# A change to a kernel

A Trainium2 kernel in raw Bass. Each change is traced through the code before it is run; then its result is given, and at the end why.

## The inputs

From the reference program:

~~~python
D_MODEL = 1024
BATCH = 1
SEQ = 256
DEPTH = 2
CONV_DIM = 512
CONV_WIDTH = 3
NSA_HEADS = 8
NSA_GROUPS = 2
HEADS_PER_GROUP = NSA_HEADS // NSA_GROUPS
HEAD_DIM = 64
ROT_DIM = HEAD_DIM // 4
ROPE_THETA = 500000.0
CMP_BLOCK = 32
CMP_STRIDE = 16
CMP_HIDDEN = 256
SLC_BLOCK = 64
N_SELECT = 16
WINDOW = 512
MEM_LEN = 256
MEM_HEADS = 4
MEM_HEAD_DIM = 128
D_FF = 2816
Q_BLOCK = 128
EPS = 1e-6
NEG = -1e30
BIG = 1e30
SPLIT_SIZES = (CONV_DIM, CONV_DIM, CONV_DIM, NSA_HEADS * HEAD_DIM, 6 * NSA_GROUPS * HEAD_DIM, 3 * NSA_HEADS, MEM_HEADS * MEM_HEAD_DIM, 3 * D_MODEL)
MIX_IN = 3 * CONV_DIM + NSA_HEADS * HEAD_DIM + 6 * NSA_GROUPS * HEAD_DIM + 3 * NSA_HEADS + MEM_HEADS * MEM_HEAD_DIM + 3 * D_MODEL
RMS_EPS = 1e-6
SSD_HEAD_DIM = 64
SSD_D_INNER = D_MODEL
SSD_HEADS = SSD_D_INNER // SSD_HEAD_DIM
SSD_GROUPS = 4
SSD_D_STATE = 128
SSD_CONV = 4
SSD_CHUNK = 256
SSD_CONV_DIM = SSD_D_INNER + 2 * SSD_GROUPS * SSD_D_STATE
DIL_HEAD_DIM = 64
DIL_HEADS_PER_GROUP = 8
def setup_inputs(seed=0):
    out = dict(first_inputs(seed))
    for name, value in second_inputs(seed + 1).items():
        if name != "x":
            out[name + "_2"] = value
    return out
def setup_inputs(seed=0):
    import zlib
    import numpy as np
    out = dict(_drawn_inputs(seed))
    spreads = {}
    factors = {'mem_norm': 6.194,
     'cmp_pos_k': 8.0,
     'cmp_k_b1': 31.362,
     'cmp_v_b1': 8.0,
     'even_conv_b_2': 8.0,
     'even_ssd_norm_w_2': 2.826,
     'even_q_norm_2': 8.0,
     'even_k_norm_2': 8.0,
     'odd_norm_w_2': 8.0,
     'odd_q_norm_2': 8.0,
     'odd_k_norm_2': 8.0}
    for name, (base, spread) in spreads.items():
        noise = np.random.default_rng([zlib.crc32(name.encode()), seed]).standard_normal(out[name].shape)
        drawn = base * np.exp(spread * noise) if base else spread * noise
        out[name] = jnp.asarray(drawn.astype(out[name].dtype))
    for name, factor in factors.items():
        out[name] = (out[name] * factor).astype(out[name].dtype)
    return out
~~~

## The kernel

This version passes the check below. Parts that the changes do not touch are left out, as marked.

~~~python
from contextlib import ExitStack
import concourse.bass as bass
import numpy as np
from concourse import mybir
F32 = mybir.dt.float32
F32R = mybir.dt.float32r
I32 = mybir.dt.int32
ALU = mybir.AluOpType
ACT = mybir.ActivationFunctionType
AX = mybir.AxisListType
P = 128
SEQ, NT = 256, 2
D, KD = 1024, 8
DEPTH = 2
FF = 2816
FT = FF // P
# ... lines 17 to 28 left out
CHUNK, SLOTS = 3072, 4
# ... lines 30 to 33 left out
FFN_CHUNKS, A_CHUNKS, B_CHUNKS, C_CHUNKS, D_CHUNKS = FT, 8, 1, 3, 4
# ... lines 35 to 45 left out
LAYER_CHUNKS = AT_FFN2 + FFN_CHUNKS
EVEN_IN, EVEN_OUT = 22, 4
ODD_B, ODD_A, ODD_OUT = 8, 3, 3
AT_EA = DEPTH * LAYER_CHUNKS
AT_EO = AT_EA + EVEN_IN
AT_OB = AT_EO + EVEN_OUT
AT_OA = AT_OB + ODD_B
AT_OO = AT_OA + ODD_A
CHUNKS = AT_OO + ODD_OUT
# ... lines 55 to 61 stand in the diff
U_OUT, U_EO, U_OO = (3 * at for at in (AT_OUT, AT_EO, AT_OO))
N_OUT, N_EO, N_OO = KD, 12, 8
N_BRANCH = 12
N_FFN, N_A, N_B, N_GATE, N_OB, N_OA = 3 * FT, 24, 3, 24, 24, 8
EARLY_GATES = 4
AB_UNITS = [*range(U_A, U_A + N_A), *range(U_B, U_B + N_B)]
# ... lines 68 to 75 stand in the diff
    def tiles(kind, some):
        return [(kind, t) for t in some]
    order = block(0) + tiles("xbc", range(0, 5)) + block(1) + tiles("xbc", range(5, 10)) + block(2)
# ... lines 79 to 83 left out
EVEN_AT = {name: n for n, name in enumerate(EVEN_ORDER)}
N_EVEN = len(EVEN_ORDER)
TAIL_SPLIT = [*range(U_EVEN, U_EVEN + N_EVEN), *range(U_EO, U_EO + N_EO), *range(U_OB, U_OB + N_OB),
# ... lines 87 to 92 left out
assert 3 * LAYER_CHUNKS % HIGHS == 0 and U_B % HIGHS <= HIGHS - N_B
PLACES = 4
def place(u):
    for kind, first, n in (("gate", U_GATE, N_GATE), ("branch", U_BRANCH, N_BRANCH)):
        if first <= u < first + n:
# ... lines 98 to 103 stand in the diff
        return ("ring", u - U_OO - 2) if u - U_OO >= 4 else ("odd_out", u - U_OO)
    return "ring", u % HIGHS
def held_before(u):
# ... lines 107 to 129 stand in the diff
    [n for f in range(CF) for n in (("u", f), ("cg", f), ("bg", f))]
    + [("q", a) for a in range(4)] + [("kslc", 0), ("kwin", 0)]
    + [("kc", 0), ("vc", 0)] + [("qm", h) for h in range(4)]
)
ROPED = [("q", a) for a in range(4)] + [("kslc", 0), ("kwin", 0)]
MIX_UNITS = [("mem", h, 0) for h in range(4)] + [("nsa", a, branch) for a in range(4) for branch in range(2)]
EVEN_UNITS = [("dil", h, 0) for h in range(8)]
ODD_UNITS = [("moba", p, 0) for p in range(MOBA_H // 2)]
# ... lines 138 to 144 left out
def gates_at(s):
    first = EARLY_GATES + 2 * min(s, 8) + max(min(s, len(MIX_UNITS)) - 8, 0)
    return range(first, first + (2 if s < 8 else 1 if s < len(MIX_UNITS) else 0))
class Jobs:
    def __init__(self):
        self.turn = dict.fromkeys(BANKS, 0)
        self.count = [0] * 8
        self.number = {}
    def add(self, ring, *name):
        at = FIRST_BANK[ring] + self.turn[ring] % BANKS[ring]
# ... lines 155 to 159 left out
    def norm(self, name):
        for i in range(NT):
            for half in range(2):
                self.add("T", "norm", name, i, half)
# ... lines 164 to 195 left out
    for kind, at in MIX_TILES:
        j.add("G", kind, at)
    for kind, at in ROPED:
# ... lines 199 to 258 left out
FRONT = Jobs()
FRONT.norm("mem")
LAYER, TAIL = layer_jobs(), tail_jobs()
# ... lines 262 to 276 left out
    at, found = 0, {}
# ... lines 278 to 281 left out
def build(nc, weights, par, par2, const, posts, x_in, mem_in, pos_in, out):
    ctx = ExitStack()
    with ctx:
# ... lines 285 to 293 left out
        full = [sem(f"full{b}") for b in range(8)]
        free = [sem(f"free{b}") for b in range(8)]
        lay = [0]
        class Job:
            def __init__(self, *name, plus=0):
                part = FRONT if name in FRONT.number else LAYER if name in LAYER.number else TAIL
                self.at, n = part.number[name]
                self.bank = psum[:, self.at, :]
                before = 0 if part is FRONT else lay[0] * LAYER.count[self.at] + FRONT.count[self.at]
                self.round = before + n + plus
                self.full, self.free = full[self.at], free[self.at]
            def wait_empty(self, eng):
                eng.wait_ge(self.free, self.round + 1)
            def wait_full(self, eng):
                eng.wait_ge(self.full, self.round + 1)
            def wait_emptied(self, eng):
                eng.wait_ge(self.free, self.round + 2)
# ... lines 311 to 313 left out
        class Split:
            def __init__(self, u, it=0):
# ... lines 316 to 323 stand in the diff
                before, rounds = ((DEPTH * len(LAYER_SPLIT), 0) if tail else
                                  (lay[0] * len(LAYER_SPLIT), lay[0] * (LAYER_CHUNKS // SLOTS)))
                before = before + it * (3 * SLOTS)
                self.slot, part = u // 3 % SLOTS, slice(u % 3 * UNIT, (u % 3 + 1) * UNIT)
                self.arrived = 16 * (rounds + it + (u // 3 // SLOTS + 1))
                self.room = before + (free_at + HIGHS)
                self.count = before + (n + 1)
# ... lines 331 to 337 stand in the diff
            eng.wait_ge(h_room, unit.room)
            eng.activation(unit.high, unit.raw, ACT.Copy).then_inc(h_ready, 1)
        def low_part(eng, u, it=0):
            unit = Split(u, it)
            eng.wait_ge(h_ready, unit.count)
            eng.tensor_tensor(unit.low, unit.raw, unit.high.bitcast(F32), ALU.subtract).then_inc(l_ready, 1)
        def input_low(eng, k, i, half):
            eng.wait_ge(nH_ready, 4 * (k - 1) + (2 * i + half + 1))
            ks = slice(4 * half, 4 * half + 4)
            eng.tensor_tensor(hL[:, i, ks, :], h_whole[:, i, ks, :], hH[:, i, ks, :].bitcast(F32), ALU.subtract)\
                .then_inc(nL_ready[i], 1)
# ... lines 349 to 352 left out
        ring, ring_r = two_names("ring", [P, SLOTS, CHUNK])
# ... lines 354 to 364 left out
        def A2(name):
            return p2[:, par2_at[name][0]:par2_at[name][1]]
        ident = C("ident")
        x = sb("x", [P, NT, D])
        xs, xs_r = two_names("xs", [P, NT, D])
# ... lines 370 to 373 left out
        ss, std, rstd = small[:, 2:4], small[:, 4:6], small[:, 6:8]
# ... lines 375 to 386 left out
        REGION = 22700
        region, region_r = two_names("region", [P, REGION])
# ... lines 389 to 402 left out
        at_y = r1.at
        yconvT, ynsaT, ymemT = r1.take(CF, SEQ), r1.take(4, SEQ), r1.take(4, SEQ)
        hmT = region[:, r1.at - 8 * SEQ:r1.at].rearrange("p (k t) -> p k t", k=KD)
        at_q = r1.at
# ... lines 407 to 412 left out
        at_mk = r1.at
# ... lines 414 to 418 left out
        at_h = r1.at
# ... lines 420 to 451 left out
        H_ring = region_r[:, 0:HIGHS * UNIT]
        highs = [H_ring[:, s * UNIT:(s + 1) * UNIT] for s in range(HIGHS)]
# ... lines 454 to 458 left out
        gate_highs = [region_r[:, at_h:at_h + UNIT], region_r[:, at_h + UNIT:at_h + 2 * UNIT],
                      act_r[:, :, :, :].rearrange("p a b t -> p (a b t)"),
                      region_r[:, at_q:at_q + UNIT]]
        def tiles_of(ap, n):
            return ap.rearrange("p (k t) -> p k t", k=n)
        mergedH = tiles_of(PTs_r[:, :, :].rearrange("p u n -> p (u n)")[:, 0:KD * SEQ], KD)
        mergedL = tiles_of(region_r[:, at_q:at_q + KD * SEQ], KD)
# ... lines 466 to 471 stand in the diff
        even_highs = [region_r[:, at_xtok:at_xtok + UNIT], region_r[:, at_xtok + UNIT:at_xtok + 2 * UNIT],
                      hH_buffer[:, 0:UNIT], hH_buffer[:, UNIT:2 * UNIT], None, None, None,
                      region_r[:, at_yt:at_yt + UNIT], region_r[:, at_yt + UNIT:at_yt + 2 * UNIT]]
        even_highs += [region_r[:, at_qk + n * UNIT:at_qk + (n + 1) * UNIT] for n in (3, 4, 5)]
        oddH = tiles_of(gpost_r[:, :, :].rearrange("p s n -> p (s n)"), KD)
        oddL = tiles_of(region_r[:, at_qk:at_qk + KD * SEQ], KD)
        odd_highs = [region_r[:, at_qk + n * UNIT:at_qk + (n + 1) * UNIT] for n in (3, 4, 5, 2)]
        yH = region_r[:, at_mk:at_mk + 12 * SEQ].rearrange("p (k t) -> p k t", k=12)
        yL = region_r[:, at_y:at_y + 12 * SEQ].rearrange("p (k t) -> p k t", k=12)
        y_whole = region[:, at_y:at_y + 12 * SEQ].rearrange("p (k t) -> p k t", k=12)
        branch_highs = [buffer[:, half * UNIT:(half + 1) * UNIT]
                        for buffer in (hH_buffer, xs_r[:, :, :].rearrange("p i n -> p (i n)")) for half in range(2)]
# ... lines 484 to 489 stand in the diff
        h_room = sem("h_room")
        nH_ready, nL_ready = sem("nH_ready"), [sem(f"nL_ready{i}") for i in range(NT)]
        yH_ready, yL_ready = sem("yH_ready"), sem("yL_ready")
        g_steps = sem("g_steps")
# ... lines 494 to 497 left out
        ident_in, const_in, par_in, par2_in = (sem(n) for n in ("ident_in", "const_in", "par_in", "par2_in"))
        x_here, mem_here, pos_here = sem("x_here"), sem("mem_here"), sem("pos_here")
        x_ready = sem("x_ready")
        std_ready = sem("std_ready")
        root_ready = sem("root_ready")
        xs_ready = sem("xs_ready")
# ... lines 504 to 521 left out
        class Own:
# ... lines 523 to 528 left out
            def settle(self):
                self.eng.wait_ge(self.sem, self.before + lay[0] * self.per_layer + self.n)
# ... lines 531 to 534 left out
        def layers(eng, body, counter=None):
# ... lines 536 to 547 left out
        def repeat(eng, n, body):
            with eng.Fori(0, n) as index:
                body(index)
# ... lines 551 to 584 left out
        def _(sp):
            lay[0] = 0
            first = P + 1
            sp.dma_start(rope_out[:, 0, :].bitcast(I32), pos_in[0].partition_broadcast(P)).then_inc(pos_here, 16)
            sp.dma_start(cst[:, 0:first], const[:, 0:first]).then_inc(ident_in, 16)
# ... lines 590 to 592 left out
            for s in range(SLOTS):
                sp.dma_start(ring[:, s, :], weights[s]).then_inc(w_full[s], 16)
            sp.dma_start(cst[:, first:], const[:, first:]).then_inc(const_in, 16)
            sp.dma_start(p2[:, :], par2).then_inc(par2_in, 16)
            def round_of_slots(r):
                for s in range(SLOTS):
                    sp.wait_ge(w_used[s], r + (s == LAST_SLOT))
                    sp.dma_start(ring[:, s, :], weights[r * SLOTS + s]).then_inc(w_full[s], 16)
# ... lines 601 to 603 left out
            for i in range(NT):
                for half in range(2):
                    Job("odd_out", 2 * i + half).wait_emptied(sp)
# ... lines 607 to 609 left out
        def _(pool):
            lay[0] = 0
            def norm_low(k):
                for half in range(2):
                    input_low(pool, k, 0, half)
            def lows(units):
                for u in units:
                    low_part(pool, u)
            lows(range(U_FFN1, U_FFN1 + AHEAD))
            def body():
                for j, slot in enumerate((0, 1, 0)):
                    norm_low(1 + j + 3 * lay[0])
                    if j == 2:
                        low_part(pool, U_FFN2 + AHEAD_2)
                    pool.wait_ge(x_ready, 2 + 6 * lay[0] + (2 if j == 2 else 0))
                    pool.dma_start(gpost[:, slot, :], posts[3 * lay[0] + j].partition_broadcast(P))\
                        .then_inc(gp_full[slot], 16)
                    if j == 1:
                        pool.wait_ge(l_ready, Split(U_GATE).count - 1)
# ... lines 629 to 636 stand in the diff
            norm_low(8)
        @block.tensor
        def _(pe):
            lay[0] = 0
            used = []
            def mm(bank, lhsT, rhs, start, stop, signal=None):
                ins = pe.matmul(bank, lhsT, rhs, start=start, stop=stop)
                if signal is not None:
                    ins.then_inc(signal, 1)
                elif used:
                    ins.then_inc(used.pop(0), 1)
            def turn(bank, tile, signal=None):
                ins = pe.transpose(bank, tile, ident)
                if signal is not None:
                    ins.then_inc(signal, 1)
                elif used:
                    ins.then_inc(used.pop(0), 1)
# ... lines 654 to 660 left out
            def norm(name, k, tiles=range(NT)):
                for i in tiles:
                    pe.wait_ge(xs_ready, NT * k + i + 1)
                    for half in range(2):
                        job = Job("norm", name, i, half)
                        job.wait_empty(pe)
                        for kk in range(4):
                            f = 4 * half + kk
                            turn(job.bank[:, kk * P:(kk + 1) * P], xs[:, i, f * P:(f + 1) * P],
                                 job.full if kk == 3 else None)
# ... lines 671 to 680 left out
            def products(out, lhs, rhs, start, stop, signal=None):
                pairs = ((0, 0), (0, 1), (1, 0))
                for n, (a, b) in enumerate(pairs):
                    mm(out, lhs[a], rhs[b], start and n == 0, stop and n == 2, signal if n == 2 else None)
            def split_tile(job, half, u, signal, it=0):
                unit = Split(u, it)
                to = job.bank[:, half * SEQ:(half + 1) * SEQ].rearrange("p (i t) -> p i t", i=NT)
                pe.wait_ge(h_ready, unit.count)
# ... lines 689 to 692 left out
                pe.wait_ge(l_ready, unit.count)
# ... lines 694 to 700 left out
            def ffn(f, k):
# ... lines 702 to 705 left out
                outs = [Job(("ffn_out", f), j) for j in range(4)]
                def up(t, it=0):
                    job = Job("ff", f, t, plus=2 * it)
                    job.wait_empty(pe)
                    ua, ub = at + (3 * t - 1 if t else 0), at + (3 * t if t else 1)
                    split_tile(job, 0, ua, h_room, it)
                    if ua % 3 == 2:
                        used.append(w_used[ua // 3 % SLOTS])
                    split_tile(job, 1, ub, job.full, it)
                    used.append(h_room)
                def down(t, it=0, first=False, last=False):
                    Job("ff", f, t, plus=2 * it).wait_emptied(pe)
                    u = at + (3 * t + 4 if t < FT - 1 else 3 * t + 2)
                    unit = Split(u, it)
                    pe.wait_ge(l_ready, unit.count)
                    for j, out_job in enumerate(outs):
                        i, half = j // 2, j % 2
                        if first:
                            out_job.wait_empty(pe)
                        products(out_job.bank, [g[:, t % 2, i * P:(i + 1) * P] for g in (gH, gL)],
                                 [w[:, half * 512:(half + 1) * 512] for w in (unit.high, unit.low)],
                                 first, last, out_job.full if last else h_room if j == 3 else None)
                    if last:
                        used.extend((w_used[u // 3 % SLOTS], h_room))
                both = [Job("ff", f, i) for i in range(NT)]
                def rows(i, some):
                    for kk in some:
                        unit = Split(at + kk // 2)
                        if i == 0:
                            pe.wait_ge(l_ready, unit.count)
# ... lines 736 to 752 left out
                def first_down(i):
                    Job("gT", i).wait_emptied(pe)
                    unit = Split(at + 4)
                    pe.wait_ge(l_ready, unit.count)
                    for half in range(2):
                        outs[2 * i + half].wait_empty(pe)
                        products(outs[2 * i + half].bank, [g[:, 0, i * P:(i + 1) * P] for g in (gH, gL)],
                                 [w[:, half * 512:(half + 1) * 512] for w in (unit.high, unit.low)],
                                 True, False, h_room if i and half else None)
                if f == 0:
                    up(0)
                    up(1)
                    down(0, first=True)
                else:
                    rows(0, range(KD))
                    norm(("ffn", f), k, [1])
                    rows(1, range(0, 4))
                    turned(0)
                    rows(1, range(4, KD))
# ... lines 772 to 783 stand in the diff
                    jobs = [Job("S", tag, s, b) for b in range(2)]
                    for job in jobs:
                        job.wait_empty(pe)
                    for n in range(NT):
                        for b, job in enumerate(jobs):
                            mm(job.bank[:, n * P:P + n * SEQ], q_of(s, b)[:, n * P:(n + 1) * P],
                               k_of(s, b)[:, 0:(n + 1) * P], True, True, job.full if n else None)
# ... lines 791 to 825 left out
                def branch_outputs(s):
# ... lines 827 to 842 left out
                    for n, (o, v, p, first) in enumerate(todo):
                        last = n == len(todo) - 1
# ... lines 845 to 884 left out
            def mixer(k):
# ... lines 886 to 910 left out
                def rotated():
                    if turn_next:
# ... lines 913 to 916 left out
                        pe.matmul(job.bank[:, 0:SEQ], C("rotate"), rope_in[:, ROPED.index((kind, at)), :],
                                  start=True, stop=True).then_inc(job.full, 1)
# ... lines 919 to 925 left out
                pe.wait_ge(l_ready, Split(U_B + N_B - 1).count)
# ... lines 927 to 1016 left out
                for m in range(KD):
                    for b in range(3):
# ... lines 1019 to 1024 left out
                        pe.wait_ge(l_ready, unit.count)
# ... lines 1026 to 1043 left out
            def project_rows(name, first, k, parts, before, i, some):
                jobs = [Job(name, 2 * i + half) for half in range(2)]
                for n in some:
                    unit = Split(first + n)
                    if i == 0:
                        before(n)
                        pe.wait_ge(l_ready, unit.count)
# ... lines 1051 to 1061 left out
            def token_block(name, c, u, last, weave=lambda j: None):
                jobs = [Job(name, c, i) for i in range(NT)]
                for kk in range(KD):
                    unit = Split(u + kk // 2)
                    if kk % 2 == 0:
                        pe.wait_ge(l_ready, unit.count)
# ... lines 1068 to 1093 left out
            def body():
# ... lines 1095 to 1110 left out
            def first_rows(i, some):
                for kk in some:
                    u = even_unit("eb", 0, kk // 2)
                    unit, job = Split(u), Job("eb", 0, i)
                    if i == 0:
                        pe.wait_ge(l_ready, unit.count)
# ... lines 1117 to 1139 left out
            pe.wait_ge(l_ready, unit.count)
# ... lines 1141 to 1185 left out
            def last_rows(n):
                u = even_unit("eb", 10, n)
                unit = Split(u)
                pe.wait_ge(l_ready, unit.count)
# ... lines 1190 to 1201 left out
            outs = [Job("scan", j) for j in range(4)]
            for n in range(9):
# ... lines 1204 to 1214 left out
                if n >= 1:
                    pe.wait_ge(decay_done, n)
                    for hh in range(2):
# ... lines 1218 to 1223 left out
                        last = h % 8 == 7
# ... lines 1225 to 1268 left out
            last = len(ODD_UNITS) - 1
# ... lines 1270 to 1291 left out
        def _(act_):
            lay[0] = 0
            own = Own(act_, sem("act_own"), ACT_OWN)
            def table(func):
                own(act_.activation(small[:, 15:16], eps4, func))
            def norm(k, source=x, after=None, tiles=range(NT)):
                for i in tiles:
                    if after is not None:
                        for half in range(2):
                            Job(after, 2 * i + half).wait_emptied(act_)
                    elif source is x:
                        act_.wait_ge(x_ready, NT * (k - 1) + i + 1)
                    own(act_.activation(junk, source[:, i, :], ACT.Square, accum_out=ss[:, i:i + 1]))
                    own.settle()
                    act_.activation(std[:, i:i + 1], ss[:, i:i + 1], ACT.Sqrt, bias=eps, scale=1.0 / D)\
                        .then_inc(std_ready, 1)
            def scale_first(n):
                act_.wait_ge(root_ready, n)
                act_.activation(xs[:, 0, :], x[:, 0, :], ACT.Copy, scale=rstd[:, 0:1]).then_inc(xs_ready, 1)
            def post(name, weight, tiles=range(NT)):
                for i in tiles:
                    for half in range(2):
                        Job(name, 2 * i + half).wait_full(act_)
                    y = psum[:, 4 + 2 * i:6 + 2 * i, :].rearrange("p b n -> p (b n)")
                    own(act_.activation(junk, y, ACT.Square, accum_out=pss[:, i:i + 1]))
                    own.settle()
                    act_.activation(pstd[:, i:i + 1], pss[:, i:i + 1], ACT.Sqrt, bias=eps if weight == 1.0 else eps4,
                                    scale=1.0 / (D * weight**2))\
                        .then_inc(post_std, 1)
            def split(first, lo, hi):
                for u in range(first + lo, first + hi):
                    high_part(act_, u)
            def norm_parts(name, tiles=range(NT)):
                for i in tiles:
                    for half in range(2):
                        Job("norm", name, i, half).wait_emptied(act_)
                        act_.activation(hH[:, i, 4 * half:4 * half + 4, :],
                                        h_whole[:, i, 4 * half:4 * half + 4, :], ACT.Copy).then_inc(nH_ready, 1)
            def ffn(f, k):
                if f == 0:
                    norm_parts(("ffn", f))
                first = U_FFN2 if f else U_FFN1
                split(first, AHEAD_2 + 1 if f else AHEAD, HIGHS)
                table(ACT.Silu)
                def silu(t, it=0):
                    job = Job("ff", f, t, plus=2 * it)
                    job.wait_full(act_)
                    act_.activation(sil[:, t % 2, :], job.bank[:, 0:SEQ], ACT.Silu).then_inc(sil_ready, 1)
                def body(it):
                    for c in range(SLOTS):
# ... lines 1342 to 1358 stand in the diff
            def attention(tag, units, extra=None):
                base = unit_base(tag)
                def exps(s):
# ... lines 1362 to 1365 left out
                    for n, ((a, b), c) in enumerate(todo):
# ... lines 1367 to 1371 left out
                def evacuate(s, branches):
                    kind = units[s][0]
                    for b in branches:
                        job = Job("PT", tag, s, b)
                        if b == 0 and s >= 2:
                            before, a, branch = units[s - 2]
# ... lines 1378 to 1393 left out
            def mixer(k):
# ... lines 1395 to 1513 left out
                for u in OUT_UNITS[5:]:
                    high_part(act_, u)
                split(U_FFN2, 0, AHEAD_2)
                for i in range(NT):
                    post("mixed", 1.0, [i])
                    if i == 1:
                        split(U_FFN2, AHEAD_2, AHEAD_2 + 1)
                    norm(k + 1, tiles=[i])
                    norm_parts(("ffn", 1), [i])
            act_.wait_ge(x_ready, 2)
            table(ACT.Sqrt)
            act_.wait_ge(mem_here, 16)
            norm(0, xs)
            act_.activation(small[:, 14:15], eps, ACT.Copy).then_inc(h_room, HIGHS - 1)
            act_.wait_ge(xs_ready, NT)
            act_.wait_ge(x_here, 16)
            norm(1)
            split(U_FFN1, 0, AHEAD)
            def body():
                ffn(0, 1 + 3 * lay[0])
# ... lines 1534 to 1541 stand in the diff
                highs_done[0] = max(highs_done[0], n)
            def convolved(t):
                act_.wait_ge(conv_done, t + 2)
                act_.activation(xbcT[:, t, :], cv[:, t % 2, :], ACT.Silu, bias=A2("cb")[:, t:t + 1])\
# ... lines 1546 to 1550 left out
            def tiles_convolved(some):
                for t in some:
                    highs_to(EVEN_AT["xbc", t] + HIGHS)
# ... lines 1554 to 1557 left out
            def block_copied(c, turned=((), (), (), ()), root_at=None):
                for j in range(4):
                    if j == root_at:
                        qk_root(1, 0, DIL_H)
                    highs_to(EVEN_AT["eb", c, j] + HIGHS)
                    for n in turned[j]:
                        qk, f = divmod(2 * n, 12)
                        job = Job("qkT", "dil", n)
                        copy(job, QK[:, qk, :, f * P:(f + 2) * P].rearrange("p i (t c) -> p t i c", t=2),
                             job.bank.rearrange("p (t i c) -> p t i c", t=2, i=NT), scale=A2(("qs_dil", "ks_dil")[qk]))
                for i in range(NT):
                    job = Job("eb", c, i)
                    if c < 6:
                        copy(job, QK[:, c // 3, i, c % 3 * 512:(c % 3 + 1) * 512], job.bank)
                    elif c < 9:
# ... lines 1573 to 1580 stand in the diff
            act_.wait_ge(gains_ready, 1)
            block_copied(0)
            tiles_convolved(range(0, 5))
# ... lines 1584 to 1598 left out
            own(act_.activation(neg_a, A2("alog"), ACT.Exp))
# ... lines 1600 to 1656 left out
            norm(8, after="even_out", tiles=[0])
            split(U_OB, 0, AHEAD)
            norm(8, after="even_out", tiles=[1])
# ... lines 1660 to 1696 left out
        def _(dve):
            lay[0] = 0
            own = Own(dve, sem("dve_own"), DVE_OWN)
            def scaled(i, k, source=x):
                dve.wait_ge(std_ready, NT * k + i + 1)
# ... lines 1702 to 1705 left out
            def norm(name, k, gain, dst=None, scale=None, tiles=range(NT)):
                def turned(i, half):
                    job = Job("norm", name, i, half)
                    job.wait_full(dve)
                    if dst is None:
                        to = h_whole[:, i, 4 * half:4 * half + 4, :]
                    else:
                        to = dst[:, 4 * half:4 * half + 4, i * P:(i + 1) * P]
                    tiles = job.bank.rearrange("p (k t) -> p k t", k=4)
                    if gain is None:
                        ins = dve.tensor_copy(to, tiles)
                    else:
                        ins = dve.tensor_tensor(to, tiles, bc(gain[:, 4 * half:4 * half + 4], 2, P), ALU.mult)
                    ins.then_inc(job.free, 1)
                if 0 in tiles:
                    turned(0, 0)
                    if scale == "early":
                        scaled(1, k)
                    turned(0, 1)
                    if scale == "late":
                        scaled(1, k)
                if 1 in tiles:
                    turned(1, 0)
                    turned(1, 1)
                if dst is None and 1 in tiles:
                    input_low(dve, k, 1, 0)
                    input_low(dve, k, 1, 1)
            def split(first, lo, hi):
                for u in range(first + lo, first + hi):
                    low_part(dve, u)
            def post(name, p, slot, loads, tiles=range(NT), root_of=None):
                dve.wait_ge(gp_full[slot], 16 * loads)
                for i in tiles:
                    dve.wait_ge(post_std, NT * p + i + 1)
                    own(dve.reciprocal(prstd[:, i:i + 1], pstd[:, i:i + 1]))
                    own.settle()
                    jobs = [Job(name, 2 * i + half) for half in range(2)]
                    for half, job in enumerate(jobs):
# ... lines 1744 to 1755 stand in the diff
                first = U_FFN2 if f else U_FFN1
                ahead = AHEAD_2 + 1 if f else AHEAD
                dve.wait_ge(l_ready, Split(first + ahead).count - 1)
                split(first, ahead, HIGHS)
                if f == 0:
                    dve.tensor_tensor(hmT, memT, bc(A("gmem"), 2, SEQ), ALU.mult).then_inc(hm_ready, 1)
                def gated(t, it=0):
                    job = Job("ff", f, t, plus=2 * it)
# ... lines 1764 to 1774 stand in the diff
                    dve.wait_ge(sil_ready, lay[0] * (2 * FT) + (f * FT + i) + 1)
                    dve.tensor_tensor(gT[:, i, :], sil[:, i, :], job.bank[:, SEQ:2 * SEQ], ALU.mult).then_inc(job.free, 1)
                def first_parts(i):
                    job = Job("gT", i)
                    before = lay[0] * (2 * FT) + (f * FT + i)
                    cols = slice(i * P, (i + 1) * P)
                    job.wait_full(dve)
                    for t in range(2):
                        dve.tensor_copy(gH[:, t, cols], job.bank[:, t * P:(t + 1) * P]).then_inc(g_steps, 1)
                    dve.wait_ge(g_steps, 2 * before + 2)
                    dve.tensor_tensor(gL[:, :, cols], job.bank[:, 0:SEQ].rearrange("p (t n) -> p t n", t=2),
                                      gH[:, :, cols].bitcast(F32), ALU.subtract).then_inc(job.free, 1)
                def lows(c, it):
                    for n in range(3):
                        low_part(dve, first + HIGHS + 3 * c + n, it)
                if f == 0:
                    def body(it):
                        for c in range(SLOTS):
                            gated(c, it)
                            lows(c, it)
                    repeat(dve, (FT - 2) // SLOTS, body)
                    gated(FT - 2)
                    gated(FT - 1)
                else:
                    def body(it):
                        for c in range(SLOTS):
                            lows(c, it)
                            gated(2 + c, it)
# ... lines 1803 to 1809 stand in the diff
                    kind = units[s][0]
                    S_, m = scores_of(kind, s), mx3[:, s % 2, :]
                    n = SCORE_BUFFERS
                    if s >= n:
                        Job("PT", tag, s - n, BRANCHES[units[s - n][0]] - 1).wait_full(dve)
                    for b in range(BRANCHES[kind]):
# ... lines 1816 to 1827 left out
                        for i, ((o, n), c) in enumerate(zip(to, at)):
# ... lines 1829 to 1875 left out
            def mixer(k, p):
# ... lines 1877 to 1958 left out
                dve.tensor_tensor(flat_cs, flat_cs, bc(cstat[:, 0, :], 2, NCMP), ALU.subtract).then_inc(cmp_sub, 1)
# ... lines 1960 to 1988 left out
                def lows(s):
                    if s - 1 in Y_STEPS:
                        branch_low(Y_STEPS.index(s - 1))
# ... lines 1992 to 2000 left out
                for m in range(KD):
                    for b in range(3):
                        if (m, b) == (6, 1):
                            dve.wait_ge(l_ready, Split(U_OUT).count - 1)
# ... lines 2005 to 2063 left out
            norm("mem", 0, None, memT)
# ... lines 2065 to 2068 left out
            def body():
                own.settle()
                own(dve.tensor_copy(pl[:, :], pars[:, lay[0] * n_par:(lay[0] + 1) * n_par]))
                own.settle()
                ffn(0, 1 + 3 * lay[0], A("g1"))
# ... lines 2074 to 2092 stand in the diff
            for name in ("qs_dil", "ks_dil", "qs_moba", "ks_moba"):
                for half in range(2):
                    own(dve.memset(A2(name)[half * HD:half * HD + 2 * ROT, :], 1.0))
            own.settle()
            dve.memset(small[:, 52:53], 0.0).then_inc(gains_ready, 1)
            for t in range(16):
                lows_to(EVEN_AT["xbc", t] + 4)
                w = A2("cw")[:, 4 * t:4 * t + 4]
# ... lines 2101 to 2269 left out
            def even_out(unit, job, rows):
# ... lines 2271 to 2307 left out
            def turned_states(n):
# ... lines 2309 to 2311 left out
                dve.tensor_tensor(even_mixedT[:, 4 * half:4 * half + 4, i * P:(i + 1) * P],
                                  job.bank.rearrange("p (k t) -> p k t", k=4),
                                  bc(A2("gssd")[:, 4 * half:4 * half + 4], 2, P), ALU.mult).then_inc(job.free, 1)
            def states_low(n):
# ... lines 2316 to 2318 left out
                dve.tensor_tensor(evenL[:, some, cols], even_mixedT[:, some, cols], evenH[:, some, cols].bitcast(F32),
                                  ALU.subtract).then_inc(eL_ready, 1)
# ... lines 2321 to 2344 left out
            for j in (0, 1):
                Job("even_out", j).wait_emptied(dve)
            scaled(0, 8)
            residual("even_out", [2, 3])
            for j in (2, 3):
                Job("even_out", j).wait_emptied(dve)
# ... lines 2351 to 2362 left out
            dve.wait_ge(l_ready, Split(U_OB + AHEAD).count - 1)
# ... lines 2364 to 2366 left out
            def odd_out(unit, job, rows):
# ... lines 2368 to 2426 left out
        at = 0
# ... lines 2428 to 2453 left out
    tiles = [mtile(w, o * CONV + f * P) for f in range(CF) for o in (0, 2, 1)]
# ... lines 2455 to 2550 left out
~~~

## The check

Each version is built for the chip and then run in the instruction-level simulator with its race detector on. The run must end, and the outputs must be finite and agree with the reference within bounds. A version can fail by a data race, a semaphore race, a deadlock, NaN or inf, wrong values, a read of memory that it has not written, or a refusal by the build. The simulator fills memory that was never written with NaN and refuses most reads of bytes that still belong to an earlier tile.

## Change 1, to the kernel above

~~~diff
--- before.py
+++ after.py
@@ -55,7 +55,7 @@
 LAST_SLOT = (LAYER_CHUNKS - 1) % SLOTS
 assert LAYER_CHUNKS % SLOTS == 0 and CHUNKS % SLOTS == 0
 UNIT, HIGHS = CHUNK // 3, 6
-AHEAD, AHEAD_2 = 2, 3
+AHEAD, AHEAD_2, AHEAD_E = 2, 3, 3
 U_FFN1, U_A, U_B, U_GATE = (3 * at for at in (AT_FFN1, AT_A, AT_B, AT_GATE))
 U_BRANCH, U_FFN2 = 3 * AT_BRANCH, 3 * AT_FFN2
 U_EVEN, U_OB, U_OA = (3 * at for at in (AT_EA, AT_OB, AT_OA))
@@ -68,8 +68,11 @@
 GATE_UNITS = [*range(U_GATE, U_GATE + N_GATE)]
 BRANCH_UNITS = [*range(U_BRANCH, U_BRANCH + N_BRANCH)]
 OUT_UNITS = [*range(U_OUT, U_OUT + N_OUT)]
+LATE = [3 * t + (4 if t < FT - 1 else 2) for t in range(FT - 5, FT)]
+HELD = [U_FFN2 + u for u in LATE[:3]]
 LAYER_SPLIT = [*range(U_FFN1, U_FFN1 + N_FFN), *AB_UNITS, *GATE_UNITS, *BRANCH_UNITS, *OUT_UNITS,
                *range(U_FFN2, U_FFN2 + N_FFN)]
+LAYER_USED = [u for u in LAYER_SPLIT if u - U_FFN2 not in LATE] + [U_FFN2 + u for u in LATE]
 def even_order():
     def block(c):
         return [("eb", c, j) for j in range(4)]
@@ -98,6 +101,8 @@
             return kind, (u - first) % PLACES
     if U_OUT <= u < U_OUT + N_OUT:
         return "out", u - U_OUT
+    if u in HELD:
+        return "held", HELD.index(u)
     if U_EO <= u < U_EO + N_EO:
         return ("ring", u - U_EO - 4) if 4 <= u - U_EO < 7 else ("even_out", u - U_EO)
     if U_OO <= u < U_OO + N_OO:
@@ -107,23 +112,26 @@
     kind, at = place(u)
     if kind == "out":
         return GATE_UNITS[-1] if at < 3 else BRANCH_UNITS[-1]
+    if kind == "held":
+        return OUT_UNITS[-1]
     if kind == "even_out":
         return U_EVEN if at < 2 else U_EVEN + N_EVEN - 1
     if kind == "odd_out":
         return U_OB + N_OB - 1
     return None
-def occupants(units, before):
-    last = {place(u): n for n, u in zip(range(-HIGHS, 0), before)}
+def occupants(units, used, before):
+    turn = {u: n for n, u in enumerate(used)}
+    last = {place(u): n - len(before) for n, u in enumerate(before) if place(u)[0] == "ring"}
     free_at = []
-    for n, u in enumerate(units):
+    for u in units:
         if place(u) not in last:
             held = held_before(u)
-            last[place(u)] = units.index(u - place(u)[1]) - 1 if held is None else units.index(held)
-        free_at.append(last[place(u)] + 1)
-        last[place(u)] = n
+            last[place(u)] = turn[units[units.index(u - place(u)[1]) - 1] if held is None else held]
+        free_at.append(max(last[place(u)] + 1, 1 - HIGHS))
+        last[place(u)] = turn[u]
     return free_at
-LAYER_ROOM = occupants(LAYER_SPLIT, LAYER_SPLIT[-HIGHS:])
-TAIL_ROOM = occupants(TAIL_SPLIT, LAYER_SPLIT[-HIGHS:])
+LAYER_ROOM = occupants(LAYER_SPLIT, LAYER_USED, LAYER_USED)
+TAIL_ROOM = occupants(TAIL_SPLIT, TAIL_SPLIT, LAYER_USED)
 BANKS = {"G": 2, "T": 2, "Y": 4}
 FIRST_BANK = {"G": 0, "T": 2, "Y": 4}
 MIX_TILES = (
@@ -316,8 +324,9 @@
                 tail = u >= U_EVEN
                 table, room = (TAIL_SPLIT, TAIL_ROOM) if tail else (LAYER_SPLIT, LAYER_ROOM)
                 if not tail and u >= 3 * LAYER_CHUNKS:
-                    n = len(LAYER_SPLIT) + table.index(u - 3 * LAYER_CHUNKS)
-                    free_at = n - HIGHS + 1
+                    n = table.index(u - 3 * LAYER_CHUNKS)
+                    free_at = len(LAYER_SPLIT) + room[n]
+                    n += len(LAYER_SPLIT)
                 else:
                     n = table.index(u)
                     free_at = room[n]
@@ -331,7 +340,13 @@
                 self.raw, self.low = ring[:, self.slot, part], ring_r[:, self.slot, part]
                 kind, at = place(u)
                 self.high = {"ring": highs, "gate": gate_highs, "branch": branch_highs, "out": out_highs,
-                             "even_out": even_highs, "odd_out": odd_highs}[kind][at]
+                             "even_out": even_highs, "odd_out": odd_highs, "held": held_highs}[kind][at]
+                if kind == "held":
+                    self.low = held_lows[at]
+        def next_unit():
+            return U_EVEN if lay[0] == DEPTH - 1 else 3 * LAYER_CHUNKS
+        def next_ahead():
+            return AHEAD_E if lay[0] == DEPTH - 1 else AHEAD
         def high_part(eng, u, it=0):
             unit = Split(u, it)
             eng.wait_ge(w_full[unit.slot], unit.arrived)
@@ -466,6 +481,9 @@
         out_highs = [gate_highs[0], gate_highs[1], gate_highs[2]]
         out_highs += [region_r[:, at_y + n * UNIT:at_y + (n + 1) * UNIT] for n in range(3)]
         out_highs += [region_r[:, at_mk + n * UNIT:at_mk + (n + 1) * UNIT] for n in range(2)]
+        held_highs = [region_r[:, a:a + UNIT] for a in (at_h, at_h + UNIT, at_mk)]
+        held_lows = [region_r[:, a:a + UNIT] for a in (at_mk + UNIT, at_y, at_q)]
+        g_late = region_r[:, at_q + 6 * SEQ:at_q + 12 * SEQ].rearrange("p (t h c) -> p t h c", t=3, h=2)
         at_qk, at_yt, at_xtok = 24 * SEQ, 17408, 19456
         evenH = tiles_of(region_r[:, at_qk:at_qk + 12 * SEQ], 12)
         evenL = tiles_of(region_r[:, 12 * SEQ:24 * SEQ], 12)
@@ -484,6 +502,10 @@
         Y_GROUPS = [(0, 4), (8, 12), (4, 5), (5, 6), (6, 7), (7, 8)]
         g_parts = region_r[:, at_g:at_g + 4 * SEQ].rearrange("p (h c t) -> p h c t", h=2, c=2)
         gH, gL = g_parts[:, 0], g_parts[:, 1]
+        def gated_parts(f, t):
+            if f and t >= FT - 3:
+                return g_late[:, t - (FT - 3), 0], g_late[:, t - (FT - 3), 1]
+            return gH[:, t % 2], gL[:, t % 2]
         w_full = [sem(f"w_full{s}") for s in range(SLOTS)]
         w_used = [sem(f"w_used{s}") for s in range(SLOTS)]
         h_ready, l_ready = sem("h_ready"), sem("l_ready")
@@ -629,8 +651,8 @@
                         lows(GATE_UNITS + BRANCH_UNITS)
                         pool.wait_ge(l_ready, Split(U_FFN2).count - 1)
                         lows(range(U_FFN2, U_FFN2 + AHEAD_2))
-                pool.wait_ge(l_ready, Split(3 * LAYER_CHUNKS).count - 1)
-                lows(range(3 * LAYER_CHUNKS, 3 * LAYER_CHUNKS + AHEAD))
+                pool.wait_ge(l_ready, Split(next_unit()).count - 1)
+                lows(range(next_unit(), next_unit() + next_ahead()))
             layers(pool, body)
             pool.wait_ge(l_ready, Split(U_OB).count - 1)
             lows(range(U_OB, U_OB + AHEAD))
@@ -772,12 +794,33 @@
                     first_down(0)
                     turned(1)
                     first_down(1)
+                def down_rows(t, i):
+                    unit = Split(at + (3 * t + 4 if t < FT - 1 else 3 * t + 2))
+                    if i == 0:
+                        Job("ff", f, t).wait_emptied(pe)
+                        pe.wait_ge(l_ready, unit.count)
+                    last = t == FT - 1
+                    for half in range(2):
+                        out_job = outs[2 * i + half]
+                        products(out_job.bank, [g[:, i * P:(i + 1) * P] for g in gated_parts(f, t)],
+                                 [w[:, half * 512:(half + 1) * 512] for w in (unit.high, unit.low)],
+                                 False, last, out_job.full if last else h_room if i and half else None)
                 def body(it):
                     for c in range(SLOTS):
                         up(2 + c, it)
                         down(1 + c, it)
-                repeat(pe, (FT - 2) // SLOTS, body)
-                down(FT - 1, last=True)
+                if f == 0:
+                    repeat(pe, (FT - 2) // SLOTS, body)
+                    down(FT - 1, last=True)
+                else:
+                    repeat(pe, (FT - 2) // SLOTS - 1, body)
+                    for t in range(FT - 4, FT):
+                        up(t)
+                        down_rows(t - 1, 0)
+                    down_rows(FT - 1, 0)
+                    for t in range(FT - 5, FT):
+                        down_rows(t, 1)
+                    used.extend((w_used[(at + LATE[-1]) // 3 % SLOTS], h_room))
             def attention(tag, units, q_of, k_of, v_of, extra=None, before=None):
                 base = unit_base(tag)
                 def pair_scores(s):
@@ -1342,17 +1385,30 @@
                         silu(c, it)
                         for n in range(3):
                             high_part(act_, first + HIGHS + 3 * c + n, it)
-                repeat(act_, (FT - 2) // SLOTS, body)
+                if f == 0:
+                    repeat(act_, (FT - 2) // SLOTS, body)
+                else:
+                    repeat(act_, (FT - 2) // SLOTS - 1, body)
+                    for t in range(FT - 6, FT - 2):
+                        silu(t)
+                        for n in range(3):
+                            high_part(act_, first + HIGHS + 3 * t + n)
                 silu(FT - 2)
                 silu(FT - 1)
                 table(ACT.Sqrt)
-                if f == 1:
-                    split(3 * LAYER_CHUNKS, 0, AHEAD)
-                post(("ffn_out", f), 0.5)
-                if f == 1:
-                    norm(k + 1, tiles=[0])
-                    scale_first(lay[0] + 1)
-                    norm(k + 1, tiles=[1])
+                if f == 0:
+                    post(("ffn_out", f), 0.5)
+                    return
+                split(next_unit(), 0, next_ahead())
+                post(("ffn_out", f), 0.5, [0])
+                norm(k + 1, tiles=[0])
+                scale_first(lay[0] + 1)
+                post(("ffn_out", f), 0.5, [1])
+                if lay[0] == DEPTH - 1:
+                    act_.wait_ge(par2_in, 16)
+                    norm_parts("even", [0])
+                    split(U_EVEN, AHEAD_E, HIGHS - 1)
+                norm(k + 1, tiles=[1])
             def copy(job, dst, src, func=ACT.Copy, **kw):
                 job.wait_full(act_)
                 act_.activation(dst, src, func, **kw).then_inc(job.free, 1)
@@ -1534,8 +1590,7 @@
                 mixer(2 + 3 * lay[0])
                 ffn(1, 3 + 3 * lay[0])
             layers(act_, body, own)
-            act_.wait_ge(par2_in, 16)
-            highs_done = [AHEAD]
+            highs_done = [HIGHS - 1]
             def highs_to(n):
                 for u in TAIL_SPLIT[highs_done[0]:min(n, N_EVEN)]:
                     high_part(act_, u)
@@ -1573,8 +1628,6 @@
                         copy(job, V[:, i, (c - 6) * 512:(c - 5) * 512], job.bank)
                     else:
                         copy(job, Z[:, i, (c - 9) * 512:(c - 8) * 512], job.bank)
-            norm_parts("even", [0])
-            highs_to(HIGHS - 1)
             norm_parts("even", [1])
             highs_to(HIGHS)
             act_.wait_ge(conv_done, 1)
@@ -1744,12 +1797,12 @@
                         cols = slice(half * 512, (half + 1) * 512)
                         dve.scalar_tensor_tensor(xs[:, i, cols], job.bank, prstd[:, i:i + 1], gpost[:, slot, cols],
                                                  ALU.mult, ALU.mult).then_inc(job.free, 1)
-                    if i == 1 and root_of is not None:
-                        dve.wait_ge(std_ready, NT * root_of + 1)
-                        dve.reciprocal(rstd[:, 0:1], std[:, 0:1]).then_inc(root_ready, 1)
                     for job in jobs:
                         job.wait_emptied(dve)
                     dve.tensor_tensor(x[:, i, :], x[:, i, :], xs[:, i, :], ALU.add).then_inc(x_ready, 1)
+                    if i == 0 and root_of is not None:
+                        dve.wait_ge(std_ready, NT * root_of + 1)
+                        dve.reciprocal(rstd[:, 0:1], std[:, 0:1]).then_inc(root_ready, 1)
             def ffn(f, k, gain):
                 if f == 0:
                     norm(("ffn", f), k, gain, scale="early")
@@ -1764,11 +1817,12 @@
                     before = lay[0] * (2 * FT) + it * SLOTS + (f * FT + t)
                     dve.wait_ge(sil_ready, before + 1)
                     g = gT[:, t % 2, :]
+                    high, low = gated_parts(f, t)
                     dve.tensor_tensor(g, sil[:, t % 2, :], job.bank[:, SEQ:2 * SEQ], ALU.mult).then_inc(g_steps, 1)
                     dve.wait_ge(g_steps, 2 * before + 1)
-                    dve.tensor_copy(gH[:, t % 2, :], g).then_inc(g_steps, 1)
+                    dve.tensor_copy(high, g).then_inc(g_steps, 1)
                     dve.wait_ge(g_steps, 2 * before + 2)
-                    dve.tensor_tensor(gL[:, t % 2, :], g, gH[:, t % 2, :].bitcast(F32), ALU.subtract)\
+                    dve.tensor_tensor(low, g, high.bitcast(F32), ALU.subtract)\
                         .then_inc(job.free, 1)
                 def first_gated(i):
                     job = Job("ff", f, i)
@@ -1803,7 +1857,11 @@
                     for i in range(NT):
                         first_gated(i)
                         first_parts(i)
-                    repeat(dve, (FT - 2) // SLOTS, body)
+                    repeat(dve, (FT - 2) // SLOTS - 1, body)
+                    for t in range(FT - 4, FT):
+                        for n in range(3):
+                            low_part(dve, first + HIGHS + 3 * (t - 2) + n)
+                        gated(t)
             def attention(tag, units, evacuate, extra=None):
                 base = unit_base(tag)
                 def front(s):
@@ -2074,19 +2132,21 @@
                 post(("ffn_out", 0), 3 * lay[0], 0, 2 * lay[0] + 1)
                 mixer(2 + 3 * lay[0], 3 * lay[0] + 1)
                 ffn(1, 3 + 3 * lay[0], A("g2"))
-                post(("ffn_out", 1), 3 * lay[0] + 2, 0, 2 * lay[0] + 2, root_of=4 + 3 * lay[0])
+                post(("ffn_out", 1), 3 * lay[0] + 2, 0, 2 * lay[0] + 2, [0], root_of=4 + 3 * lay[0])
+                if lay[0] == DEPTH - 1:
+                    dve.wait_ge(par2_in, 16)
+                    norm("even", 7, A2("ge"), tiles=[0])
+                    for half in range(2):
+                        input_low(dve, 7, 0, half)
+                post(("ffn_out", 1), 3 * lay[0] + 2, 0, 2 * lay[0] + 2, [1])
             layers(dve, body, own)
-            dve.wait_ge(par2_in, 16)
-            lows_done = [AHEAD]
+            lows_done = [AHEAD_E]
             def lows_to(n):
                 for u in TAIL_SPLIT[lows_done[0]:min(n, N_EVEN)]:
                     low_part(dve, u)
                 lows_done[0] = max(lows_done[0], n)
-            norm("even", 7, A2("ge"), tiles=[0])
-            for half in range(2):
-                input_low(dve, 7, 0, half)
             scaled(1, 7)
-            dve.wait_ge(l_ready, Split(U_EVEN + AHEAD).count - 1)
+            dve.wait_ge(l_ready, Split(U_EVEN + AHEAD_E).count - 1)
             lows_to(HIGHS - 1)
             norm("even", 7, A2("ge"), tiles=[1])
             dve.memset(xp[:, :, 0:3], 0.0).then_inc(conv_done, 1)
~~~

### Trace

1. Hunks in order.
- AHEAD_E = 3 is added.
- LATE, HELD and LAYER_USED set a new release order for the last FFN2 units.
- place, held_before and occupants gain "held" and a clamp.
- Split takes room from the table, and held units get their own high and low buffers.
- next_unit and next_ahead test `lay[0] == DEPTH - 1`.
- held_highs, held_lows and g_late are views of region at at_h, at_mk, at_y and at_q.
- pool splits the next units by next_unit.
- pe gets down_rows: FFN2's last five down products go token tile 0 first, then tile 1.
- act unrolls the last four trips, posts per tile, and in the last layer runs `norm_parts("even", [0])` and two more U_EVEN highs inside the layer body.
- dve moves root_of behind tile 0, unrolls FFN2's end, and in the last layer runs `norm("even", 7, ...)` for tile 0 inside the body.
- The corresponding tail calls go away.

2. Release order. FT = 22, so LATE = 55, 58, 61, 64, 65. The pe loop runs 4 trips: up 2..17, down 1..16. Then up(18) uses 53 and 54, and down_rows(17, 0) uses 55 without release. This continues to up(21) with 62 and 63, then down_rows(20, 0) on 64 and down_rows(21, 0) on 65. The tile 1 pass releases 55, 58, 61 and 64 by `h_room if i and half`, and 65 by `used.extend`. That is LAYER_USED exactly.

3. Ring slots. Do chunks get freed too early? up releases a chunk at `ua % 3 == 2`, so chunk 18 (54..56) is freed at 56 while tile 1 still needs 55. The low of 55 is in held_lows and its high in held_highs, and pe has waited for l_ready of 56, which counts 55. Units 64 and 65 stay in chunk 21, released at the end by `w_used[(at + LATE[-1]) // 3 % SLOTS]`. No reuse too early.

4. Room. U_FFN2 is a multiple of 6, so 60 sits in high slot 0, 62..65 in 2..5, and slot 1 last held 49. From the end of LAYER_USED: 65 is -1, 64 is -2, 63 is -6, 62 is -7, 60 is -8. The next free_at values are -5 (clamped), -5, -5, -5, -1, 0. Each is at or after its occupant's release. U_EVEN 0..2 need the release of 63, and unit 4 needs 64. ACT does unit 4 after `post(..., [1])`, which waits for tile 1's banks. Good.

5. Engine order at FFN2's end. ACT: silu(16) then highs 54..56, up to silu(19) then highs 63..65. DVE: lows 54..56, gated(18), up to lows 63..65, gated(21). High 65 needs 59 released in up(20), which needs gated(18); nothing there waits on 65. up(21) needs low 63, which DVE makes before gated(21). No cycle.

6. Gated parts. t = 17 is in gH[1], 18 in gH[0], and 19..21 in g_late. All five live until the tile 1 pass, and no later t writes gH. g_late is 3 x 2 x 256 = 1536 elements at at_q + 1536, past held_lows at at_q..at_q + 1024. held_before names OUT_UNITS[-1], so the out_highs and mergedL uses of those bytes are behind. What lies further along after at_q is left out.

7. Root and x. post [0] adds to x, increments x_ready, then waits std_ready at NT * (4 + 3 lay) + 1. ACT's norm(k + 1, [0]) with k = 3 + 3 lay waits that x_ready and supplies it. scale_first waits root_ready, and the xs row has been read by the finished add. Closed.

8. The moved even norm. DVE now calls `norm("even", 7, A2("ge"), tiles=[0])` inside body, where lay[0] is 1 if the `lay[0] == DEPTH - 1` test holds. turned(0, half) does `Job("norm", name, i, half)` and `job.wait_full(dve)`. Which round does that Job have? Job says `before = 0 if part is FRONT else lay[0] * LAYER.count[self.at] + FRONT.count[self.at]`. Two layers' jobs precede the tail, so the correct base is 2 * LAYER.count + FRONT.count, unless TAIL's own numbers already contain one layer.

9. Can TAIL contain it? The line is `LAYER, TAIL = layer_jobs(), tail_jobs()`. tail_jobs runs before LAYER is bound, and `self.count = [0] * 8` starts a Jobs object at zero, so numbering from zero is the plain reading. Then tail code must run with lay[0] = DEPTH = 2, and before the change these calls did stand after layers(...). The body of layers and lines 262 to 276 are left out, so an adjustment there cannot be excluded, but the diff changes neither Job nor those lines.

10. Consequence. In the body, for bank 2, the wait is full >= FRONT.count + LAYER.count + 1. By the end of layer 1, pe has already raised full[2] to about FRONT.count + 2 * LAYER.count, and LAYER.count[2] is several, since each layer has its own norms. The wait is met at once. DVE then reads bank 2 into h_whole with nothing ordering it after pe's transpose for "even". pe cannot even start that until ACT's scale_first gives xs_ready NT * 7 + 1, which follows DVE's root_ready by a whole activation. So the read comes early on any plausible schedule.

11. ACT's side is the same: `Job("norm", name, i, half).wait_emptied(act_)` in norm_parts("even", [0]) takes a round one layer short, so ACT's copy h_whole to hH is not held behind DVE's write. pe writes PSUM for the even norm with its own round from the tail, so its write and DVE's read of that bank are unordered. The Trainium skill's PSUM page says that engines on one bank need a semaphore, since the chip does not arbitrate.

12. Could `lay[0]` be a loop register instead? Own's `lay[0] * self.per_layer` and the per-layer copy into pl hint at a hardware loop, but the lines are left out. A Python test on a register would not select the last layer at run time. That would be a fault too, but it rests on unseen lines.

13. Weighing. The FFN2 reordering, its rooms, held buffers and waits close. The moved tail Jobs, built while lay[0] is still 1, wait for a count one layer too low, so DVE and ACT should touch the norm bank and h_whole with nothing ordering them after the producer. The forecast is a data race on the T bank of the even norm, reported before wrong values matter, and a pass would need unseen numbering to hide the offset.

Verdict before the run: it fails with a data race (chance of passing: 27 in 100).

### Result

The version failed with a data race.

~~~text
RaceCondition: Single-core race (core 0)
WRITE(xs) without proper synchronization with prior op WRITE(xs) which is DVE instruction #1304, but this WRITE is only synchronized with DVE instructions through #1303.
Prior Instruction I-14499 : DVE TensorTensor wait:S[full2]>=26 out=[dt.float32@xs_set:[[2048, 128], [1, 512]]] in=[dt.float32@psum_set+1024:[[4096, 128], [1, 512]], dt.float32@p2_set:[[412, 128], [1, 4], [0, 128]]] op=AluOpType.mult  update:S[free2]++1
Current Instruction I-11615 : ACT Activation wait:S[root_ready]>=2 out=[dt.float32@xs_set:[[2048, 128], [1, 1024]]] in=[dt.float32@x_set:[[2048, 128], [1, 1024]], 0, dt.float32@small_set+6:[[96, 128], [1, 1]], 0] func=ActivationFunctionType.Copy  update:S[xs_ready]++1
~~~

## Trying a fix

Steps 8 and 10 found this. DVE #1304 is the moved turned(0, 0): its full2>=26 omits one layer's rounds, so it can write xs before ACT's scale_first, which waits for root_ready>=2 and is ordered only through #1303. Tail jobs must count DEPTH layers wherever they are issued.

~~~diff
--- before.py
+++ after.py
@@ -308,5 +308,6 @@
                 self.at, n = part.number[name]
                 self.bank = psum[:, self.at, :]
-                before = 0 if part is FRONT else lay[0] * LAYER.count[self.at] + FRONT.count[self.at]
+                passed = DEPTH if part is TAIL else lay[0]
+                before = 0 if part is FRONT else passed * LAYER.count[self.at] + FRONT.count[self.at]
                 self.round = before + n + plus
                 self.full, self.free = full[self.at], free[self.at]
~~~

Both moved halves, DVE's norm and ACT's norm_parts, now wait for the rounds that the tensor engine raises in the tail, and that chain follows scale_first. The tail's other jobs likely keep their numbers, because lay[0] is likely DEPTH there. No cycle shows: ACT posts tile 1 before norm_parts. The remaining risk is a later hazard in left-out region layouts or tail code that this race hid. Chance of passing: 77 in 100.

The patched version passed the check.

The run confirms that the base for tail jobs cures the fault: both moved halves take their target from `Job`. The try said that both wait for rounds that the tensor engine raises; only DVE's norm waits on `full`, while ACT's `norm_parts` waits on `free`, which DVE raises after it, so ACT follows the tensor engine through DVE. Every overlap of the change stays, and no other printed place needs mending. The forecast's "lay[0] is likely DEPTH there" guessed at left-out lines; the pass fits it, but the lines are not shown. The patched version was not run on a chip.

## Why change 1 failed

A semaphore target built from a layer index must count the layers that come before the job, not those before the point where the waiting code is issued. `Job` takes that index from `lay[0]`, and TAIL numbers its jobs from zero, after all DEPTH layers. Before the change both calls stood after `layers(...)`, where `lay[0]` is presumably DEPTH (lines left out).

By the code a chip would be harmed: DVE could read bank 2 before PE's transposes, and ACT could overwrite `h_whole`. Not run there.

The trace in hindsight. The forecast was right. Steps 8 to 10 decided it. Step 13 forecast the race on the T bank; the report names the `xs` row, because `h_whole` shares it, in lines left out. Step 7's "Closed" tested that row only against the add.

Step 1's "act unrolls the last four trips" is false: the diff unrolls one trip, of four values of t. The release of 65 rides on a later PE instruction through `used`. The rooms are as step 4 said, so no slot is reused early and its conclusion stands. Step 5's "High 65 needs 59" stands; there is no cycle.

Steps 9 and 12 rested on left-out lines. The report's `root_ready>=2` shows that the code was emitted with `lay[0]` at 1, and the DVE instruction it names shows that the branch was emitted. The pass with a base of DEPTH layers shows that TAIL's numbers contain no layer, since the targets would otherwise be a layer too high and never met.

To carry over. When a call is moved from after a layer loop into its last iteration, recompute every semaphore target derived from the layer index, and check that earlier rounds of the same semaphore do not already meet it.
